# A change to a kernel

A Trainium2 kernel in Tile for eight cores. Each change is traced through the code before it is run; then its result is given, and at the end why.

## The inputs

From the reference program:

~~~python
D_MODEL = 1024
BATCH = 1
SEQ = 256
DEPTH = 1
HEAD_DIM = 64
N_GROUPS = 4
GROUP_WIDTH = D_MODEL // N_GROUPS
H_FOX = GROUP_WIDTH // HEAD_DIM
H_DIFF = GROUP_WIDTH // HEAD_DIM
DIFF_QK_DIM = HEAD_DIM // 2
H_DSA = GROUP_WIDTH // HEAD_DIM
H_IDX = 4
D_IDX = 64
K_SEL_MAX = 256
CONV_CH = GROUP_WIDTH
CONV_WIDTH = 31
Q_BLOCK = 128
NUM_BUCKETS = 32
MAX_DISTANCE = 128
N_BIAS_HEADS = H_DIFF + H_DSA
N_EXPERTS = 32
TOP_K = 4
D_FF = D_MODEL
SWIGLU_LIMIT = 7.0
SWIGLU_ALPHA = 1.702
FORGET_BIAS_INIT = 4.0
DEEPNORM_ALPHA = (2 * DEPTH) ** 0.25
DEEPNORM_BETA = (8 * DEPTH) ** -0.25
LN_EPS = 1e-5
IN_WIDTHS = (GROUP_WIDTH, GROUP_WIDTH, GROUP_WIDTH, H_FOX,
             GROUP_WIDTH, GROUP_WIDTH, GROUP_WIDTH,
             GROUP_WIDTH, GROUP_WIDTH, GROUP_WIDTH, H_IDX * D_IDX, D_IDX, H_IDX,
             2 * CONV_CH)
N_IN = sum(IN_WIDTHS)
SPLIT_POINTS = tuple(sum(IN_WIDTHS[:i + 1]) for i in range(len(IN_WIDTHS) - 1))
V_SLOTS = (2, 6, 9)
F_SLOT = 3
~~~

The reference program's inputs, by name, type and shape, before any split over the cores:

~~~text
x: bfloat16 [1, 256, 1024]
rel_bias: bfloat16 [32, 8]
w_in: bfloat16 [1, 1024, 3144]
forget_b: bfloat16 [1, 4]
diff_lambda: bfloat16 [1, 4, 32]
diff_norm_g: bfloat16 [1, 64]
conv_w: bfloat16 [1, 31, 256]
conv_b: bfloat16 [1, 256]
conv_ln_g: bfloat16 [1, 256]
conv_ln_b: bfloat16 [1, 256]
w_out: bfloat16 [1, 1024, 1024]
ln1_g: bfloat16 [1, 1024]
ln1_b: bfloat16 [1, 1024]
router_w: bfloat16 [1, 1024, 32]
router_b: bfloat16 [1, 32]
w_gu: bfloat16 [1, 32, 1024, 2048]
b_gu: bfloat16 [1, 32, 2048]
w_down: bfloat16 [1, 32, 1024, 1024]
b_down: bfloat16 [1, 32, 1024]
ln2_g: bfloat16 [1, 1024]
ln2_b: bfloat16 [1, 1024]
~~~

## The kernel

This version passes the check below. Parts that the changes do not touch are left out, as marked.

~~~python
import math
import ml_dtypes
import numpy as np
import concourse.bass as bass
import concourse.tile as tile
from concourse import mybir
BF = mybir.dt.bfloat16
F32 = mybir.dt.float32
ALU = mybir.AluOpType
ACT = mybir.ActivationFunctionType
AX = mybir.AxisListType
GROUPS = [list(range(8))]
# ... lines 13 to 15 left out
CAP = 64
NBF = ml_dtypes.bfloat16
# ... lines 18 to 22 left out
def input_shard_spec():
    c8 = ("core_a", "core_b", "hbm")
    return {
# ... lines 26 to 30 left out
        "b_gu": (None, "core_a", ("core_b", "hbm")),
# ... lines 32 to 34 left out
def _bucket(dist):
    n = np.maximum(dist, 0)
    nf = np.maximum(n, 1).astype(np.float32)
    large = 16 + (np.log(nf / np.float32(16)) / np.float32(math.log(8.0)) * np.float32(16)).astype(np.int32)
    return np.where(n < 16, n, np.minimum(large, 31))
def _tables():
    ident = np.eye(128, dtype=np.float32)
    oh = np.zeros((2, 32, 512), np.float32)
    mask = np.zeros((2, 128, 256), np.float32)
    for b in range(2):
        j = np.arange(384)
# ... lines 46 to 48 left out
        oh[b, bk[ok], j[ok]] = 1.0
        oh[b, 0, j[~ok]] = 1.0
        mask[b] = NEG * (np.arange(256)[None, :] > 128 * b + 127 - np.arange(128)[:, None])
    rs = np.zeros((128, 2, 32), np.float32)
    for p in range(128):
        for w in range(2):
            rs[p, w, 16 * w + p % 16] = 1.0
    i4 = np.zeros((128, 32), np.float32)
    for p in range(128):
        i4[p, p % 32] = 1.0
    return ident, oh, mask, rs, i4
def kernel(tc: tile.TileContext, ins: dict, outs: list) -> None:
    nc = tc.nc
# ... lines 62 to 68 stand in the diff
    own_np = np.zeros((8, 128, 2, 32), np.float32)
    for r in range(8):
        for a in range(16):
            for u in range(2):
                own_np[r, 16 * r + a, u, 16 * u + a] = 1.0
    t_own = nc.inline_tensor(own_np.reshape(8, 128, 64).astype(NBF), name="t_own")
    t_mask = nc.inline_tensor(mask_np.astype(NBF), name="t_mask")
    bias_dram = nc.dram_tensor("bias_rows", [2, 512], BF)
    pid = nc.partition_id()
    h = pid // 2
    blk = pid % 2
    grp = pid // 4
    nc.scalar.preload_act_table_set("natural_log_exp_and_others")
    def rsqrt(o, i, bias):
        nc.scalar.activation(out=o, in_=i, func=ACT.Ln, bias=bias)
        nc.scalar.activation(out=o, in_=o, func=ACT.Exp, scale=-0.5)
    with tc.sbuf_pool(name="const", bufs=1) as cp, tc.sbuf_pool(name="wts", bufs=9) as wp:
        with tc.sbuf_pool(name="front", bufs=1) as fp:
# ... lines 87 to 107 stand in the diff
            wh = fp.tile([128, 8, 9, 64], BF, name="wh")
            slots = [(8, DK), (7, DQ), (2, FK), (3, SK), (0, FQ), (1, SQ), (4, FV), (5, SV), (6, DV)]
            for n, (i, base) in enumerate(slots):
                nc.sync.dma_start(out=wh[:, :, i, :], in_=w_in[:, :, bass.ds(base + h * 64, 64)])
            cwr = fp.tile([32, 32], BF, name="cwr")
            nc.vector.memset(cwr[:], 0.0)
            nc.gpsimd.dma_start(out=cwr[0:31, :], in_=ins["conv_w"][0])
            wf = fp.tile([128, 8, 1], BF, name="wf")
            nc.gpsimd.dma_start(out=wf[:], in_=w_in[:, :, bass.ds(FF + h, 1)])
            cb = fp.tile([128, 32], BF, name="cb")
            nc.gpsimd.dma_start(out=cb[:], in_=ins["conv_b"][0:1, :].to_broadcast([128, 32]))
            fb = fp.tile([128, 1], BF, name="fb")
            nc.gpsimd.dma_start(out=fb[:], in_=ins["forget_b"][0:1, 0:1].to_broadcast([128, 1]))
            wo = fp.tile([64, 12, 128], BF, name="wo")
            nc.sync.dma_start(out=wo[:], in_=ins["w_out"][0][0:768, :].rearrange("(s p) c -> p s c", p=64))
            woc = fp.tile([128, 2, 128], BF, name="woc")
            nc.sync.dma_start(out=woc[:], in_=ins["w_out"][0][768:1024, :].rearrange("(s p) c -> p s c", p=128))
            wg_t, wd_t, pieces = [], [], []
            for e in range(16):
                a = wp.tile([128, 8, 512], BF, name="wg")
                d = wp.tile([128, 2, 1024], BF, name="wd", bufs=7)
                wg_t.append(a)
                wd_t.append(d)
            issued = []
            def sync_dep(i, on):
                tc.add_manual_dep(i.ins, on.ins.name, mybir.DependencyInfo(mybir.DependencyClass.Sync, mybir.DependencyReason.DATA), reason="weights queue")
            def load_weights(n, after=None):
                for _ in range(n):
                    j = len(issued)
                    e, part = j // 3, j % 3
                    if part < 2:
                        src = ins["w_gu"][0, e].rearrange("(k p) c -> p k c", p=128)[:, 4 * part:4 * part + 4, :]
                        dm = nc.sync.dma_start(out=wg_t[e][:, 4 * part:4 * part + 4, :], in_=src)
                    else:
                        dm = nc.sync.dma_start(out=wd_t[e][:], in_=ins["w_down"][0, e].rearrange("(k p) c -> p k c", p=128))
                    if j >= 3:
                        sync_dep(dm, issued[j - 3])
                    if after is not None:
# ... lines 146 to 152 stand in the diff
            ones = cp.tile([128, 128], BF, name="ones")
            nc.vector.memset(ones[:], 1.0)
            eps = cp.tile([128, 1], F32, name="eps")
            nc.vector.memset(eps[:], EPS)
            epsd = cp.tile([128, 1], F32, name="epsd")
            nc.vector.memset(epsd[:], 64 * EPS)
            onesf = cp.tile([128, 128], F32, name="onesf")
            nc.vector.memset(onesf[:], 1.0)
            x1T = cp.tile([128, 8, 256], BF, name="x1T")
# ... lines 162 to 191 stand in the diff
                    for kk in range(2):
                        for u in range(2):
                            nc.tensor.transpose(tp[:, kk, u, :], xs[:, u, (k + kk) * 128:(k + kk + 1) * 128], ident)
                    eng = nc.vector.tensor_copy if (k // 2) % 2 == 0 else nc.scalar.copy
                    eng(out=xT[:, k:k + 2, :], in_=tp[:].rearrange("p a u c -> p a (u c)"))
                xq = fp.tile([128, 8, 128], BF, name="xq")
                nc.vector.tensor_copy(out=xq[:, :, ::-1], in_=xT[:, :, bass.ds(blk * 128, 128)])
                def proj(w, mov, m, n, tag="pj", bufs=2):
                    p = ps(tag, [m, n], bufs=bufs)
# ... lines 201 to 205 left out
                for i in range(2):
                    p = proj(lambda k: wi[:, k, i * 128:(i + 1) * 128], lambda k: xq[:, k, :], 128, 128)
                    nc.scalar.copy(out=iqT[:, i, :], in_=p[:])
                ikT = fp.tile([128, 256], BF, name="ikT")
                p = ps("pj", [128, 256], bufs=2)
# ... lines 211 to 214 left out
                iw = fp.tile([128, 4], F32, name="iw")
                p = proj(lambda k: xq[:, k, :], lambda k: wi[:, k, 320:324], 128, 4)
                nc.vector.tensor_copy(out=iw[:], in_=p[:])
                sc_ps = [ps("big", [128, 2, 256], bufs=2) for _ in range(2)]
                rel_s = fp.tile([128, 4, 256], F32, name="rel_s")
                for hh in range(4):
                    r = 64 * (hh % 2)
                    nc.tensor.matmul(sc_ps[hh % 2][:, hh // 2, :], iqT[r:r + 64, hh // 2, :], ikT[r:r + 64, :], start=True, stop=True)
# ... lines 223 to 229 stand in the diff
                for r in range(8):
                    nc.vector.max(out=m8[:], in_=sco[:])
# ... lines 232 to 237 stand in the diff
                nc.scalar.activation(out=th[:], in_=th[:], func=ACT.Exp, scale=-1.0)
                h4 = fp.tile([128, 28 + 256 + 4], BF, name="h4")
                nc.gpsimd.memset(h4[:], 0.0)
                nc.scalar.activation(out=th[:], in_=th[:], func=ACT.Ln, bias=1.0)
                nc.scalar.activation(out=th[:], in_=th[:], func=ACT.Exp, scale=-1.0)
                nc.vector.tensor_tensor(out=h4[0:32, 28:284], in0=p[0:32, :], in1=th[:], op=ALU.mult)
                for j in range(1, 4):
                    nc.gpsimd.tensor_copy(out=h4[32 * j:32 * j + 32, 28 + j:28 + j + 256], in_=h4[0:32, 28:284])
                cl = fp.tile([128, 8, 32], BF, name="cl")
                cwp = ps("sm", [32, 32], BF, bufs=2)
                nc.tensor.transpose(cwp[:], cwr[:], ident[0:32, 0:32])
                cwt = fp.tile([128, 8], BF, name="cwt")
                nc.vector.memset(cwt[:], 0.0)
                for j in range(4):
                    g0 = 1 if j == 3 else 0
                    r0 = 2 - j + 4 * g0
                    nc.vector.tensor_copy(out=cwt[32 * j:32 * j + 32, g0:8], in_=cwp[:, r0:31:4])
                nc.gpsimd.tensor_tensor(out=cl[:], in0=i4.unsqueeze(1).to_broadcast([128, 8, 32]),
                                        in1=cwt[:].unsqueeze(2).to_broadcast([128, 8, 32]), op=ALU.mult)
                cps = ps("sm", [128, 2, 32], bufs=2)
# ... lines 258 to 262 left out
                nc.vector.tensor_tensor(out=cmine[:], in0=cps[:], in1=cb[:].unsqueeze(1).to_broadcast([128, 2, 32]), op=ALU.add)
                call = fp.tile([128, 2, 256], BF, name="call")
                with tc.collective(replica_groups=GROUPS, shared_outs=[call[:]], sems=1) as cc:
                    cc.remote_dma_broadcast_einops(call[:], cmine[:], remote_sem=cc.sems[0], repeat="R p u f -> S p u (R f)")
                    cc.wait_inc(cc.sems[0], 16, acquire=[call[:]])
                rw = cp.tile([128, 8, 32], BF, name="rw")
                rwv = ins["router_w"][0].rearrange("(k p) e -> p k e", p=128)
                nc.gpsimd.dma_start(out=rw[:, :, 0:16], in_=rwv[:, :, bass.ds(grp * 16, 16)])
                nc.gpsimd.dma_start(out=rw[:, :, 16:32], in_=rwv[:, :, bass.ds(16 - grp * 16, 16)])
# ... lines 272 to 279 stand in the diff
                l2b = cp.tile([32, 1024], BF, name="l2b")
                ownb = fp.tile([128, 64], BF, name="ownb")
                nc.gpsimd.dma_start(out=ownb[:], in_=t_own[bass.ds(pid, 1), :, :].rearrange("o r c -> (o r) c"))
                own = fp.tile([128, 2, 32], F32, name="own")
                nc.gpsimd.tensor_copy(out=own[:].rearrange("p u c -> p (u c)"), in_=ownb[:])
                r1g = cp.tile([32, 1024], BF, name="r1g")
                r1b = cp.tile([32, 1024], BF, name="r1b")
                nc.gpsimd.dma_start(out=r1g[:], in_=ins["ln1_g"][0:1, :].to_broadcast([32, 1024]))
                nc.gpsimd.dma_start(out=r1b[:], in_=ins["ln1_b"][0:1, :].to_broadcast([32, 1024]))
                nc.gpsimd.dma_start(out=l2g[:], in_=ins["ln2_g"][0:1, :].to_broadcast([32, 1024]))
                nc.gpsimd.dma_start(out=l2b[:], in_=ins["ln2_b"][0:1, :].to_broadcast([32, 1024]))
                kT = fp.tile([128, 256], BF, name="kT")
                p = proj(lambda k: whf[:, k, 128:256], lambda k: xT[:, k, :], 128, 256)
                nc.scalar.copy(out=kT[:], in_=p[:])
                qT = fp.tile([128, 128], BF, name="qT")
                p = proj(lambda k: whf[:, k, 0:128], lambda k: xq[:, k, :], 128, 128)
                nc.scalar.activation(out=qT[:], in_=p[:], func=ACT.Copy, scale=0.125)
                dkT = fp.tile([64, 256], BF, name="dkT")
                p = proj(lambda k: wh[:, k, 8, :], lambda k: xT[:, k, :], 64, 256)
                nc.scalar.copy(out=dkT[:], in_=p[:])
                dqT = fp.tile([64, 128], BF, name="dqT")
                p = proj(lambda k: wh[:, k, 7, :], lambda k: xq[:, k, :], 64, 128)
                nc.scalar.activation(out=dqT[:], in_=p[:], func=ACT.Copy, scale=32 ** -0.5)
                v = fp.tile([128, 2, 3, 64], BF, name="v")
                ff = fp.tile([128, 2], F32, name="ff")
                for u in range(2):
                    p = ps("pj", [128, 193], bufs=2)
# ... lines 307 to 310 left out
                    nc.scalar.copy(out=v[:, u, :, :], in_=p[:, 0:192].rearrange("p (s c) -> p s c", s=3))
                    nc.vector.tensor_scalar(out=ff[:, u:u + 1], in0=p[:, 192:193], scalar1=fb[:], scalar2=None, op0=ALU.add)
                ab = fp.tile([128, 2], F32, name="ab")
                nc.scalar.activation(out=ab[:], in_=ff[:], func=ACT.Abs)
                nc.scalar.activation(out=ab[:], in_=ab[:], func=ACT.Exp, scale=-1.0)
                nc.scalar.activation(out=ab[:], in_=ab[:], func=ACT.Ln, bias=1.0)
                sp = fp.tile([128, 2], F32, name="sp")
                nc.vector.tensor_scalar(out=sp[:], in0=ff[:], scalar1=-1.0, scalar2=0.0, op0=ALU.mult, op1=ALU.max)
                nc.vector.tensor_tensor(out=sp[:], in0=sp[:], in1=ab[:], op=ALU.add)
                spb = fp.tile([128, 2, 128], F32, name="spb")
                for u in range(2):
                    nc.vector.tensor_scalar(out=spb[:, u, :], in0=onesf[:], scalar1=sp[:, u:u + 1], scalar2=None, op0=ALU.mult)
                pp = ps("sm", [128, 32], BF, bufs=2)
                nc.tensor.transpose(pp[:], prow[:], ident[0:32, 0:32])
                prm = cp.tile([128, 32], F32, name="prm")
                nc.scalar.copy(out=prm[:], in_=pp[:])
                send = fp.tile([64, 3, 128], BF, name="send")
                def softmax_rows(s_ap, pname):
                    nm = fp.tile([128, 1], F32, name=pname + "m")
                    nc.vector.tensor_reduce(out=nm[:], in_=s_ap, axis=AX.X, op=ALU.max, negate=True)
                    pr = fp.tile([128, 256], BF, name=pname + "p")
                    sm = fp.tile([128, 1], F32, name=pname + "s")
                    nc.scalar.activation(out=pr[:], in_=s_ap, func=ACT.Exp, bias=nm[:], accum_out=sm[:])
                    rc = fp.tile([128, 1], F32, name=pname + "r")
                    nc.vector.reciprocal(out=rc[:], in_=sm[:])
                    return pr, rc
                def pv(pn, vi, name):
                    tp = ps("sm", [128, 2, 128], BF, bufs=2)
                    for u in range(2):
                        nc.tensor.transpose(tp[:, u, :], pn[:, u * 128:(u + 1) * 128], flip)
                    pT = fp.tile([128, 2, 128], BF, name=name + "T")
                    nc.scalar.copy(out=pT[:], in_=tp[:])
                    y = ps("pj", [64, 128], bufs=2)
                    for u in range(2):
                        nc.tensor.matmul(y[:], v[:, u, vi, :], pT[:, u, :], start=u == 0, stop=u == 1)
# ... lines 346 to 352 stand in the diff
                nc.vector.tensor_scalar(out=pr[:], in0=pr[:], scalar1=rc[:], scalar2=None, op0=ALU.mult)
                y = pv(pr, 0, "fx")
                nc.scalar.copy(out=send[:, 0, :], in_=y[:])
                prs = []
                for m in range(2):
                    s = ps("sc", [128, 256], bufs=2)
                    nc.tensor.matmul(s[:], dqT[32 * m:32 * m + 32, :], dkT[32 * m:32 * m + 32, :], start=True, stop=False)
                    nc.tensor.matmul(s[:], ident, bias[0][:], start=False, stop=False)
                    nc.tensor.matmul(s[:], ident, mask[:], start=False, stop=True)
                    prs.append(softmax_rows(s[:], f"df{m}"))
                (p0, r0), (p1, r1) = prs
                nc.vector.tensor_scalar(out=r1[:], in0=r1[:], scalar1=nlam[:], scalar2=None, op0=ALU.mult)
                nc.vector.tensor_scalar(out=p1[:], in0=p1[:], scalar1=r1[:], scalar2=None, op0=ALU.mult)
                pd = fp.tile([128, 256], BF, name="pd")
                nc.vector.scalar_tensor_tensor(out=pd[:], in0=p0[:], scalar=r0[:], in1=p1[:], op0=ALU.mult, op1=ALU.add)
                y = pv(pd, 2, "df")
                yd = fp.tile([64, 128], F32, name="yd")
                nc.scalar.copy(out=yd[:], in_=y[:])
                ysq = fp.tile([64, 128], BF, name="ysq")
                nc.scalar.activation(out=ysq[:], in_=y[:], func=ACT.Square)
                msq = ps("pj", [64, 128], bufs=2)
# ... lines 374 to 377 left out
                nc.vector.tensor_scalar(out=dngf[:], in0=prm[0:64, 20:21], scalar1=6.4, scalar2=None, op0=ALU.mult)
                nc.vector.scalar_tensor_tensor(out=send[:, 1, :], in0=yd[:], scalar=dngf[:], in1=rms[:], op0=ALU.mult, op1=ALU.mult)
                s = ps("sc", [128, 256], bufs=2)
                nc.tensor.matmul(s[:], qT[64:128, :], kT[64:128, :], start=True, stop=False)
                nc.tensor.matmul(s[:], ident, bias[1][:], start=False, stop=False)
                nc.tensor.matmul(s[:], ident, mask[:], start=False, stop=False)
                nc.tensor.matmul(s[:], ident, sel[:], start=False, stop=True)
                pr, rc = softmax_rows(s[:], "sx")
                nc.vector.tensor_scalar(out=pr[:], in0=pr[:], scalar1=rc[:], scalar2=None, op0=ALU.mult)
                y = pv(pr, 1, "sx")
                ysent = nc.scalar.copy(out=send[:, 2, :], in_=y[:])
                yall = fp.tile([64, 8, 3, 128], BF, name="yall")
                with tc.collective(replica_groups=GROUPS, shared_outs=[yall[:]], sems=1) as cc:
                    cc.remote_dma_broadcast_einops(yall[:], send[:], remote_sem=cc.sems[0], repeat="R p s f -> S p R s f")
                    cc.wait_inc(cc.sems[0], 16, acquire=[yall[:]])
                xn = fp.tile([128, 2, 256], BF, name="xn")
                for u in range(2):
# ... lines 395 to 399 left out
                    nc.vector.tensor_scalar(out=xn[:, u, :], in0=call[:, u, :], scalar1=mv[:, 0:1], scalar2=mv[:, 1:2], op0=ALU.subtract, op1=ALU.mult)
                yc = fp.tile([128, 2, 256], BF, name="yc")
                for c in range(2):
                    tp = ps("sm", [128, 2, 128], BF, bufs=2)
                    for u in range(2):
                        nc.tensor.transpose(tp[:, u, :], xn[:, u, c * 128:(c + 1) * 128], ident)
                    lin = fp.tile([128, 256], F32, name=f"lin{c}")
                    nc.vector.tensor_scalar(out=lin[:], in0=tp[:].rearrange("p u c -> p (u c)"), scalar1=prm[:, 16 + c:17 + c], scalar2=prm[:, 18 + c:19 + c], op0=ALU.mult, op1=ALU.add)
                    tn = fp.tile([128, 256], F32, name=f"tn{c}")
                    nc.vector.tensor_scalar(out=tn[:], in0=lin[:], scalar1=-40.0, scalar2=None, op0=ALU.max)
                    nc.scalar.activation(out=tn[:], in_=tn[:], func=ACT.Exp, scale=-1.0)
                    nc.scalar.activation(out=tn[:], in_=tn[:], func=ACT.Ln, bias=1.0)
                    nc.scalar.activation(out=tn[:], in_=tn[:], func=ACT.Exp, scale=-1.0)
                    nc.vector.tensor_tensor(out=yc[:, c, :], in0=lin[:], in1=tn[:], op=ALU.mult)
                load_weights(3, ysent)
                zp = ps("pj", [128, 2, 128], bufs=2)
                for u in range(2):
                    for c in range(2):
                        nc.tensor.matmul(zp[:, u, :], yc[:, c, u * 128:(u + 1) * 128], woc[:, c, :], start=c == 0, stop=False)
                    for n in range(12):
                        kind, hh = n // 4, n % 4
                        nc.tensor.matmul(zp[:, u, :], yall[:, 2 * hh + u, kind, :], wo[:, kind * 4 + hh, :], start=False, stop=n == 11)
                z = fp.tile([128, 2, 128], F32, name="z")
                zd = nc.vector.scalar_tensor_tensor(out=z[:], in0=xs[:, :, bass.ds(pid * 128, 128)], scalar=ALPHA, in1=zp[:], op0=ALU.mult, op1=ALU.add)
                zall = fp.tile([128, 2, 8, 128], F32, name="zall")
                with tc.collective(replica_groups=GROUPS, shared_outs=[zall[:]], sems=1) as cc:
                    cc.remote_dma_broadcast_einops(zall[:], z[:], remote_sem=cc.sems[0], repeat="R p u f -> S p u R f")
                    cc.wait_inc(cc.sems[0], 16, acquire=[zall[:]])
                load_weights(48 - len(issued), zd)
                zres = cp.tile([32, 1024], F32, name="zres")
                for c in range(2):
                    zo = ps("sc", [32, 512], bufs=2)
                    for u in range(2):
                        nc.tensor.matmul(zo[:], own[:, u, :], zall[:, u, 4 * c:4 * c + 4, :].rearrange("p r f -> p (r f)"), start=u == 0, stop=u == 1)
                    nc.scalar.copy(out=zres[:, c * 512:(c + 1) * 512], in_=zo[:])
                xh = cp.tile([128, 2, 1024], BF, name="xh")
                for u in range(2):
# ... lines 437 to 442 left out
                    nc.vector.tensor_scalar(out=xh[:, u, :], in0=zall[:, u, :, :].rearrange("p r f -> p (r f)"), scalar1=mv[:, 0:1], scalar2=mv[:, 1:2], op0=ALU.subtract, op1=ALU.mult)
                for k in range(0, 8, 2):
                    tp = ps("big", [128, 2, 2, 128], BF, bufs=2)
                    for kk in range(2):
                        for u in range(2):
                            nc.tensor.transpose(tp[:, kk, u, :], xh[:, u, (k + kk) * 128:(k + kk + 1) * 128], ident)
                    for kk in range(2):
                        i, o = tp[:, kk, :, :].rearrange("p u c -> p (u c)"), x1T[:, k + kk, :]
                        if kk == 0:
                            nc.vector.tensor_scalar(out=o, in0=i, scalar1=prm[:, k:k + 1], scalar2=prm[:, 8 + k:9 + k], op0=ALU.mult, op1=ALU.add)
                        else:
                            nc.scalar.activation(out=o, in_=i, func=ACT.Identity, scale=prm[:, k + 1:k + 2], bias=prm[:, 9 + k:10 + k])
                gates = cp.tile([128, 2, 32], F32, name="gates")
                msk = fp.tile([128, 2, 16], BF, name="msk")
                lgs = fp.tile([128, 2, 36], F32, name="lgs")
                nc.vector.memset(lgs[:], 3e38)
                for w in range(2):
                    lg = ps("sm", [128, 32], bufs=2)
                    for k in range(8):
                        nc.tensor.matmul(lg[:], x1T[:, k, w * 128:(w + 1) * 128], rw[:, k, :], start=k == 0, stop=False)
# ... lines 463 to 467 left out
                    nc.vector.tensor_scalar(out=nv[:], in0=t8[:, 0:1], scalar1=-1.0, scalar2=None, op0=ALU.mult)
# ... lines 469 to 472 left out
                    nc.scalar.activation(out=ex[:], in_=lgs[:, w, 0:32], func=ACT.Exp, bias=nv[:])
                    gs = fp.tile([128, 1], F32, name=f"gs{w}")
                    nc.vector.scalar_tensor_tensor(out=ex[:], in0=mk[:, 0:32], scalar=-2.9e38, in1=ex[:], op0=ALU.is_lt, op1=ALU.mult, accum_out=gs[:])
                    nc.vector.reciprocal(out=gs[:], in_=gs[:])
                    nc.vector.tensor_scalar(out=gates[:, w, :], in0=ex[:], scalar1=gs[:], scalar2=None, op0=ALU.mult)
                    nc.vector.tensor_scalar(out=msk[:, w, :], in0=mk[:, 0:16], scalar1=-2.9e38, scalar2=None, op0=ALU.is_lt)
                pps = ps("sm", [128, 3, 16], bufs=2)
                nc.tensor.matmul(pps[:, 0, :], tri, msk[:, 0, :], start=True, stop=True)
                nc.tensor.matmul(pps[:, 1, :], ones[:], msk[:, 0, :], start=True, stop=False)
                nc.tensor.matmul(pps[:, 1, :], tri, msk[:, 1, :], start=False, stop=True)
# ... lines 483 to 495 stand in the diff
            g16 = cp.tile([128, 2, 16], BF, name="g16")
            nc.vector.tensor_copy(out=g16[:], in_=gates[:, :, 0:16])
            gtp = pm.tile([16, 2, 128], BF, tag="g", name="gtp", bufs=2)
            for w in range(2):
                nc.tensor.transpose(gtp[:, w, :], g16[:, w, :], ident)
            nc.vector.tensor_scalar(out=gT[:], in0=gtp[:], scalar1=0.25, scalar2=None, op0=ALU.mult)
# ... lines 502 to 560 stand in the diff
                for c in range(2):
# ... lines 562 to 591 stand in the diff
            rmv = lp.tile([32, 2], F32, name="rmv")
            nc.vector.bn_aggr(out=rmv[:], in_=rst_[:])
            rsqrt(rmv[:, 1:2], rmv[:, 1:2], eps[0:32, :])
            nc.scalar.preload_act_table_set("exp_and_others")
            nc.vector.tensor_scalar(out=zres[:], in0=zres[:], scalar1=rmv[:, 0:1], scalar2=rmv[:, 1:2], op0=ALU.subtract, op1=ALU.mult)
            nc.gpsimd.tensor_tensor(out=zres[:], in0=zres[:], in1=r1g[:], op=ALU.mult)
            nc.gpsimd.tensor_tensor(out=zres[:], in0=zres[:], in1=r1b[:], op=ALU.add)
# ... lines 599 to 614 stand in the diff
            nc.scalar.copy(out=part[:, 1, :], in_=acc[:, 1, :])
            got = lp.tile([128, 2, 1024], BF, name="got")
            with tc.collective(replica_groups=GROUPS, shared_outs=[got[:]], sems=1) as cc:
                cc.remote_dma_broadcast_einops(got[:], part[:], remote_sem=cc.sems[0], rearrange="R (S a) w f -> S (R a) w f")
                cc.wait_inc(cc.sems[0], 16, acquire=[got[:]])
            zf = [pm.tile([32, 512], F32, tag="gu", name="zf", bufs=2) for _ in range(2)]
            for c in range(2):
                for t in range(2):
                    nc.tensor.matmul(zf[c][:], ident[0:32, 0:32], res[:, t, c * 512:(c + 1) * 512], start=t == 0, stop=False)
                for w in range(2):
                    nc.tensor.matmul(zf[c][:], rst[:, w, :], got[:, w, c * 512:(c + 1) * 512], start=False, stop=w == 1)
            st = lp.tile([32, 2, 6], F32, name="fst")
            for c in range(2):
                nc.vector.bn_stats(out=st[:, c, :], in_=zf[c][:])
            mv = lp.tile([32, 2], F32, name="fmv")
            nc.vector.bn_aggr(out=mv[:], in_=st[:])
            rsqrt(mv[:, 1:2], mv[:, 1:2], eps[0:32, :])
            zn = lp.tile([32, 1024], F32, name="zn")
            for c in range(2):
                nc.vector.tensor_scalar(out=zn[:, c * 512:(c + 1) * 512], in0=zf[c][:], scalar1=mv[:, 0:1], scalar2=mv[:, 1:2], op0=ALU.subtract, op1=ALU.mult)
            nc.vector.tensor_tensor(out=zn[:], in0=zn[:], in1=l2g[:], op=ALU.mult)
            fin = lp.tile([32, 1024], BF, name="fin")
            nc.vector.tensor_tensor(out=fin[:], in0=zn[:], in1=l2b[:], op=ALU.add)
            fall = lp.tile([32, 8, 1024], BF, name="fall")
            with tc.collective(replica_groups=GROUPS, shared_outs=[fall[:]], sems=1) as cc:
                cc.remote_dma_broadcast_einops(fall[:], fin[:], remote_sem=cc.sems[0], repeat="R p f -> S p R f")
# ... lines 641 to 644 left out
~~~

## The check

Each version is built for the chip and then run in the instruction-level simulator with its race detector on. The run must end, and the outputs must be finite and agree with the reference within bounds. A version can fail by a data race, a semaphore race, a deadlock, NaN or inf, wrong values, a read of memory that it has not written, or a refusal by the build. The simulator fills memory that was never written with NaN and refuses most reads of bytes that still belong to an earlier tile. Tile gives a tile its slot at its first write; tiles of one tag take their slots in the order in which the code first writes them, while other ready work may be reordered; a deadlock over slots is found when the kernel is built.

## Change 1, to the kernel above

~~~diff
--- before.py
+++ after.py
@@ -62,7 +62,7 @@
     out = outs[0]
     ident_np, oh_np, mask_np, rs_np, i4_np = _tables()
     tri = (np.arange(128)[:, None] < np.arange(128)[None, :]).astype(np.float32)
-    slot = np.broadcast_to(np.arange(CAP) - 128.0, (128, CAP))
+    slot = np.broadcast_to(np.arange(256) - 256.0, (128, 256))
     consts = np.concatenate([ident_np, ident_np[:, ::-1], i4_np, rs_np.reshape(128, 64), tri, slot], axis=1)
     t_const = nc.inline_tensor(consts.astype(NBF), name="t_const")
     t_oh = nc.inline_tensor(oh_np.astype(NBF), name="t_oh")
@@ -87,21 +87,21 @@
             xs = fp.tile([128, 2, 1024], BF, name="xs")
             xv = ins["x"][0].rearrange("(u p) d -> p u d", p=128)
             nc.sync.dma_start(out=xs[:, 0, :], in_=xv[:, 0, :])
-            ct = cp.tile([128, 480 + CAP], BF, name="ct")
+            ct = cp.tile([128, 736], BF, name="ct")
             nc.scalar.dma_start(out=ct[:], in_=t_const[:, :])
             ident, flip, i4 = ct[:, 0:128], ct[:, 128:256], ct[:, 256:288]
             rst = ct[:, 288:352].rearrange("p (w c) -> p w c", w=2)
-            tri, slot = ct[:, 352:480], ct[:, 480:480 + CAP]
+            tri, slot = ct[:, 352:480], ct[:, 480:736]
             nc.sync.dma_start(out=xs[:, 1, :], in_=xv[:, 1, :])
             w_in = ins["w_in"][0].rearrange("(k p) c -> p k c", p=128)
             wi = fp.tile([128, 8, 324], BF, name="wi")
             nc.sync.dma_start(out=wi[:], in_=w_in[:, :, IQ:IQ + 324])
             oh = fp.tile([32, 512], BF, name="oh")
-            nc.scalar.dma_start(out=oh[:], in_=t_oh[bass.ds(blk, 1), :, :].rearrange("o r c -> (o r) c"))
+            nc.gpsimd.dma_start(out=oh[:], in_=t_oh[bass.ds(blk, 1), :, :].rearrange("o r c -> (o r) c"))
             rel = fp.tile([32, 2], BF, name="rel")
             nc.gpsimd.dma_start(out=rel[:].unsqueeze(2), in_=ins["rel_bias"].rearrange("b (t h) -> b t h", t=2)[:, :, bass.ds(h, 1)])
             mask = fp.tile([128, 256], BF, name="mask")
-            nc.scalar.dma_start(out=mask[:], in_=t_mask[bass.ds(blk, 1), :, :].rearrange("o r c -> (o r) c"))
+            nc.gpsimd.dma_start(out=mask[:], in_=t_mask[bass.ds(blk, 1), :, :].rearrange("o r c -> (o r) c"))
             wc = fp.tile([128, 8, 64], BF, name="wc")
             nc.sync.dma_start(out=wc[:, :, 0:32], in_=w_in[:, :, bass.ds(CU + pid * 32, 32)])
             nc.sync.dma_start(out=wc[:, :, 32:64], in_=w_in[:, :, bass.ds(CU + 256 + pid * 32, 32)])
@@ -146,7 +146,7 @@
                         sync_dep(dm, after)
                         after = None
                     issued.append(dm)
-            load_weights(13)
+            load_weights(7)
             ut = fp.tile([128, 2, 256], F32, name="ut")
             nc.gpsimd.memset(ut[:], 1.0)
             nc.gpsimd.affine_select(out=ut[:], in_=ut[:], pattern=[[-128, 2], [1, 256]], compare_op=ALU.is_ge, fill=0.0, base=0, channel_multiplier=-1)
@@ -162,30 +162,6 @@
             with tc.psum_pool(name="pf", bufs=1) as pf:
                 def ps(tag, shape, dt=F32, bufs=None):
                     return pf.tile(shape, dt, tag=tag, name=tag, bufs=bufs or 1)
-                bps = ps("sm", [2, 512], bufs=2)
-                nc.tensor.matmul(bps[:], rel[:], oh[:], start=True, stop=True)
-                brow = fp.tile([2, 512], BF, name="brow")
-                nc.vector.tensor_copy(out=brow[:], in_=bps[:])
-                nc.gpsimd.dma_start(out=bias_dram[:, :], in_=brow[:])
-                bias = []
-                for i in range(2):
-                    t = fp.tile([128, 256], BF, name=f"bias{i}")
-                    nc.gpsimd.dma_start(out=t[:], in_=bass.AP(bias_dram, i * 512, [[1, 128], [1, 256]]))
-                    bias.append(t)
-                bias.append(mask)
-                dl = fp.tile([128, 4, 32], BF, name="dl")
-                nc.gpsimd.dma_start(out=dl[:], in_=ins["diff_lambda"][0:1, :, :].to_broadcast([128, 4, 32]))
-                prow = fp.tile([32, 128], BF, name="prow")
-                nc.gpsimd.memset(prow[:], 0.0)
-                for src, r0, n, w in (("ln1_g", 0, 8, 128), ("ln1_b", 8, 8, 128), ("conv_ln_g", 16, 2, 128), ("conv_ln_b", 18, 2, 128), ("diff_norm_g", 20, 1, 64)):
-                    nc.gpsimd.dma_start(out=prow[r0:r0 + n, 0:w], in_=ins[src][0].rearrange("(r c) -> r c", c=w))
-                lp2 = fp.tile([128, 2, 32], F32, name="lp2")
-                nc.vector.tensor_tensor(out=lp2[:], in0=dl[:, 0::2, :], in1=dl[:, 1::2, :], op=ALU.mult)
-                ls = fp.tile([128, 2], F32, name="ls")
-                nc.vector.tensor_reduce(out=ls[:], in_=lp2[:], axis=AX.X, op=ALU.add)
-                nc.scalar.activation(out=ls[:], in_=ls[:], func=ACT.Exp)
-                nlam = fp.tile([128, 1], F32, name="nlam")
-                nc.vector.scalar_tensor_tensor(out=nlam[:], in0=ls[:, 1:2], scalar=-0.2, in1=ls[:, 0:1], op0=ALU.add, op1=ALU.subtract)
                 xT = fp.tile([128, 8, 256], BF, name="xT")
                 for k in range(0, 8, 2):
                     tp = ps("big", [128, 2, 2, 128], BF, bufs=2)
@@ -223,7 +199,7 @@
                 for i in range(2):
                     nc.scalar.activation(out=rel_s[:, 2 * i:2 * i + 2, :], in_=sc_ps[i][:], func=ACT.Relu)
                 sco = fp.tile([128, 256], F32, name="sco")
-                nc.vector.scalar_tensor_tensor(out=sco[:], in0=rel_s[:, 0, :], scalar=iw[:, 0:1], in1=bias[2][:], op0=ALU.mult, op1=ALU.add)
+                nc.vector.scalar_tensor_tensor(out=sco[:], in0=rel_s[:, 0, :], scalar=iw[:, 0:1], in1=mask[:], op0=ALU.mult, op1=ALU.add)
                 for hh in range(1, 4):
                     nc.vector.scalar_tensor_tensor(out=sco[:], in0=rel_s[:, 2 * (hh % 2) + hh // 2, :], scalar=iw[:, hh:hh + 1], in1=sco[:], op0=ALU.mult, op1=ALU.add)
                 m8 = fp.tile([128, 8], F32, name="m8")
@@ -232,6 +208,29 @@
                     nc.vector.match_replace(out=sco[:], in_to_replace=m8[:], in_values=sco[:], imm_value=-3e38)
                 sel = fp.tile([128, 256], BF, name="sel")
                 nc.vector.tensor_scalar(out=sel[:], in0=sco[:], scalar1=-2.9e38, scalar2=NEG, op0=ALU.is_gt, op1=ALU.mult)
+                bps = ps("sm", [2, 512], bufs=2)
+                nc.tensor.matmul(bps[:], rel[:], oh[:], start=True, stop=True)
+                brow = fp.tile([2, 512], BF, name="brow")
+                nc.vector.tensor_copy(out=brow[:], in_=bps[:])
+                nc.gpsimd.dma_start(out=bias_dram[:, :], in_=brow[:])
+                bias = []
+                for i in range(2):
+                    t = fp.tile([128, 256], BF, name=f"bias{i}")
+                    nc.gpsimd.dma_start(out=t[:], in_=bass.AP(bias_dram, i * 512, [[1, 128], [1, 256]]))
+                    bias.append(t)
+                dl = fp.tile([128, 4, 32], BF, name="dl")
+                nc.gpsimd.dma_start(out=dl[:], in_=ins["diff_lambda"][0:1, :, :].to_broadcast([128, 4, 32]))
+                prow = fp.tile([32, 128], BF, name="prow")
+                nc.gpsimd.memset(prow[:], 0.0)
+                for src, r0, n, w in (("ln1_g", 0, 8, 128), ("ln1_b", 8, 8, 128), ("conv_ln_g", 16, 2, 128), ("conv_ln_b", 18, 2, 128), ("diff_norm_g", 20, 1, 64)):
+                    nc.gpsimd.dma_start(out=prow[r0:r0 + n, 0:w], in_=ins[src][0].rearrange("(r c) -> r c", c=w))
+                lp2 = fp.tile([128, 2, 32], F32, name="lp2")
+                nc.vector.tensor_tensor(out=lp2[:], in0=dl[:, 0::2, :], in1=dl[:, 1::2, :], op=ALU.mult)
+                ls = fp.tile([128, 2], F32, name="ls")
+                nc.vector.tensor_reduce(out=ls[:], in_=lp2[:], axis=AX.X, op=ALU.add)
+                nc.scalar.activation(out=ls[:], in_=ls[:], func=ACT.Exp)
+                nlam = fp.tile([128, 1], F32, name="nlam")
+                nc.vector.scalar_tensor_tensor(out=nlam[:], in0=ls[:, 1:2], scalar=-0.2, in1=ls[:, 0:1], op0=ALU.add, op1=ALU.subtract)
                 p = proj(lambda k: wc[:, k, :], lambda k: xT[:, k, :], 64, 256)
                 th = fp.tile([32, 256], F32, name="th")
                 nc.vector.tensor_scalar(out=th[:], in0=p[32:64, :], scalar1=-40.0, scalar2=None, op0=ALU.max)
@@ -272,8 +271,9 @@
                 rb = cp.tile([1, 32], BF, name="rb")
                 nc.gpsimd.dma_start(out=rb[:, 0:16], in_=ins["router_b"][:, bass.ds(grp * 16, 16)])
                 nc.gpsimd.dma_start(out=rb[:, 16:32], in_=ins["router_b"][:, bass.ds(16 - grp * 16, 16)])
-                bgu = cp.tile([16, 512], BF, name="bgu")
-                nc.gpsimd.dma_start(out=bgu[:], in_=ins["b_gu"][0])
+                bgu = cp.tile([128, 512], BF, name="bgu")
+                nc.gpsimd.memset(bgu[:], 0.0)
+                nc.gpsimd.dma_start(out=bgu[0:16, :], in_=ins["b_gu"][0])
                 bdn = cp.tile([16, 1024], BF, name="bdn")
                 nc.gpsimd.dma_start(out=bdn[:], in_=ins["b_down"][0])
                 l2g = cp.tile([32, 1024], BF, name="l2g")
@@ -346,7 +346,7 @@
                     return y
                 s = ps("sc", [128, 256], bufs=2)
                 nc.tensor.matmul(s[:], qT[0:64, :], kT[0:64, :], start=True, stop=False)
-                nc.tensor.matmul(s[:], ident, bias[2][:], start=False, stop=False)
+                nc.tensor.matmul(s[:], ident, mask[:], start=False, stop=False)
                 for u in range(2):
                     nc.tensor.matmul(s[:], spb[:, u, :], ut[:, u, :], start=False, stop=u == 1)
                 pr, rc = softmax_rows(s[:], "fx")
@@ -483,13 +483,13 @@
                 nc.tensor.matmul(pps[:, 2, :], ones[:], msk[:, 0, :], start=True, stop=False)
                 nc.tensor.matmul(pps[:, 2, :], ones[:], msk[:, 1, :], start=False, stop=True)
                 posm = cp.tile([128, 2, 16], BF, name="posm")
-                nc.vector.scalar_tensor_tensor(out=posm[:], in0=pps[:, 0:2, :], scalar=-128.0, in1=msk[:], op0=ALU.add, op1=ALU.mult)
-                cnt = cp.tile([1, 16], mybir.dt.int32, name="cnt")
-                nc.vector.tensor_copy(out=cnt[:], in_=pps[0:1, 2, :])
+                nc.vector.scalar_tensor_tensor(out=posm[:], in0=pps[:, 0:2, :], scalar=-256.0, in1=msk[:], op0=ALU.add, op1=ALU.mult)
+                cmax = cp.tile([1, 8], F32, name="cmax")
+                nc.vector.tensor_reduce(out=cmax[:], in_=pps[0:1, 2, :].rearrange("p (j i) -> p j i", i=2), axis=AX.X, op=ALU.max)
+                cnt = cp.tile([1, 8], mybir.dt.int32, name="cnt")
+                nc.vector.tensor_copy(out=cnt[:], in_=cmax[:])
                 gh = cp.tile([128, 2, 16], F32, name="gh")
                 nc.vector.tensor_scalar(out=gh[:], in0=gates[:, :, 0:16], scalar1=0.5, scalar2=None, op0=ALU.mult)
-                gov = cp.tile([128, 2, 16], F32, name="gov")
-                nc.vector.scalar_tensor_tensor(out=gov[:], in0=pps[:, 0:2, :], scalar=float(CAP), in1=gh[:], op0=ALU.is_ge, op1=ALU.mult)
         with tc.psum_pool(name="pm", bufs=1) as pm, tc.sbuf_pool(name="moe", bufs=3) as mp, tc.sbuf_pool(name="late", bufs=1) as lp:
             acc = pm.tile([128, 2, 1024], F32, name="acc")
             gT = cp.tile([16, 2, 128], BF, name="gT")
@@ -502,59 +502,49 @@
             for w in range(2):
                 for c in range(2):
                     nc.tensor.matmul(acc[:, w, c * 512:(c + 1) * 512], gT[:, w, :], bdn[:, c * 512:(c + 1) * 512], start=True, stop=False)
-            S = lp.tile([128, 2, 16, CAP], BF, name="S")
-            SG = lp.tile([128, 2, 16, CAP], BF, name="SG")
-            xg_t = {}
-            def gather(q):
-                es = slice(4 * q, 4 * q + 4)
-                for u in range(2):
-                    nc.vector.tensor_tensor(out=S[:, u, es, :], in0=posm[:, u, es].unsqueeze(2).to_broadcast([128, 4, CAP]),
-                                            in1=slot.unsqueeze(1).to_broadcast([128, 4, CAP]), op=ALU.is_equal)
-                    nc.gpsimd.tensor_tensor(out=SG[:, u, es, :], in0=S[:, u, es, :], in1=gh[:, u, es].unsqueeze(2).to_broadcast([128, 4, CAP]), op=ALU.mult)
-                xg = mp.tile([128, 8, 4, CAP], BF, name="xg")
-                for k in range(0, 8, 2):
-                    gp = pm.tile([128, 2, 4 * CAP], F32, tag="g", name="gp", bufs=2)
-                    for kk in range(2):
+            def onehot(S, SG, es, p):
+                n = es.stop - es.start
+                for u in range(2):
+                    nc.vector.tensor_tensor(out=S[:, u, :, :], in0=posm[:, u, es].unsqueeze(2).to_broadcast([128, n, CAP]),
+                                            in1=slot[:, CAP * p:CAP * p + CAP].unsqueeze(1).to_broadcast([128, n, CAP]), op=ALU.is_equal)
+                    nc.gpsimd.tensor_tensor(out=SG[:, u, :, :], in0=S[:, u, :, :], in1=gh[:, u, es].unsqueeze(2).to_broadcast([128, n, CAP]), op=ALU.mult)
+            def gather(S, xg, n):
+                per = 512 // (n * CAP)
+                for k in range(0, 8, per):
+                    gp = pm.tile([128, per, n * CAP], F32, tag="g", name="gp", bufs=2)
+                    for kk in range(per):
                         for u in range(2):
-                            nc.tensor.matmul(gp[:, kk, :], xh[:, u, (k + kk) * 128:(k + kk + 1) * 128], S[:, u, es, :].rearrange("p e c -> p (e c)"), start=u == 0, stop=u == 1)
-                    for kk in range(2):
-                        i, o = gp[:, kk, :], xg[:, k + kk, :, :].rearrange("p e c -> p (e c)")
-                        if kk == 0:
-                            nc.vector.tensor_scalar(out=o, in0=i, scalar1=prm[:, k:k + 1], scalar2=prm[:, 8 + k:9 + k], op0=ALU.mult, op1=ALU.add)
+                            nc.tensor.matmul(gp[:, kk, :], xh[:, u, (k + kk) * 128:(k + kk + 1) * 128], S[:, u, :, :].rearrange("p e c -> p (e c)"), start=u == 0, stop=u == 1)
+                    for kk in range(per):
+                        i, o, c = gp[:, kk, :], xg[:, k + kk, :, :].rearrange("p e c -> p (e c)"), k + kk
+                        if kk % 2 == 0:
+                            nc.vector.tensor_scalar(out=o, in0=i, scalar1=prm[:, c:c + 1], scalar2=prm[:, 8 + c:9 + c], op0=ALU.mult, op1=ALU.add)
                         else:
-                            nc.scalar.activation(out=o, in_=i, func=ACT.Identity, scale=prm[:, k + 1:k + 2], bias=prm[:, 9 + k:10 + k])
-                xg_t[q] = xg
-            def swiglu(gate, up_in, o, shape, gain=None):
-                g = mp.tile(shape, F32, name="g")
-                nc.vector.tensor_scalar(out=g[:], in0=gate, scalar1=7.0, scalar2=None, op0=ALU.min)
-                th = mp.tile(shape, F32, name="th")
-                nc.scalar.activation(out=th[:], in_=g[:], func=ACT.Tanh, scale=0.851)
-                up = mp.tile(shape, F32, name="up")
-                nc.vector.tensor_scalar(out=up[:], in0=up_in, scalar1=7.0, scalar2=-7.0, op0=ALU.min, op1=ALU.max)
-                nc.vector.scalar_tensor_tensor(out=up[:], in0=up[:], scalar=1.0, in1=g[:], op0=ALU.add, op1=ALU.mult)
-                if gain is None:
-                    nc.vector.scalar_tensor_tensor(out=o, in0=th[:], scalar=1.0, in1=up[:], op0=ALU.add, op1=ALU.mult)
-                else:
-                    nc.vector.tensor_scalar(out=th[:], in0=th[:], scalar1=1.0, scalar2=gain, op0=ALU.add, op1=ALU.mult)
-                    nc.vector.tensor_tensor(out=o, in0=up[:], in1=th[:], op=ALU.mult)
-            h_t = {}
-            def first(j):
+                            nc.scalar.activation(out=o, in_=i, func=ACT.Identity, scale=prm[:, c:c + 1], bias=prm[:, 8 + c:9 + c])
+            def first(j, xg, x0):
                 gu = pm.tile([128, 2, 4, CAP], F32, tag="gu", name="gu", bufs=2)
                 for i in range(2):
                     e = 2 * j + i
                     for q in range(4):
                         t, mt = q // 2, q % 2
                         cols = slice(256 * mt + t, 256 * mt + 256, 2)
-                        nc.tensor.matmul(gu[:, i, q, :], bgu[:, cols], ident[0:16, e:e + 1].to_broadcast([16, CAP]), start=True, stop=False)
+                        nc.tensor.matmul(gu[:, i, q, :], bgu[:, cols], ident[:, e:e + 1].to_broadcast([128, CAP]), start=True, stop=False)
                         for k in range(8):
-                            nc.tensor.matmul(gu[:, i, q, :], wg_t[e][:, k, cols], xg_t[e // 4][:, k, e % 4, :], start=False, stop=k == 7)
+                            nc.tensor.matmul(gu[:, i, q, :], wg_t[e][:, k, cols], xg[:, k, x0 + i, :], start=False, stop=k == 7)
                 hb = mp.tile([128, 2, 2, CAP], BF, name="hb")
-                swiglu(gu[:, :, 0:2, :], gu[:, :, 2:4, :], hb[:], [128, 2, 2, CAP])
-                h_t[j] = hb
-            def second(j, last):
+                g = mp.tile([128, 2, 2, CAP], F32, name="g")
+                nc.vector.tensor_scalar(out=g[:], in0=gu[:, :, 0:2, :], scalar1=7.0, scalar2=None, op0=ALU.min)
+                th = mp.tile([128, 2, 2, CAP], F32, name="th")
+                nc.scalar.activation(out=th[:], in_=g[:], func=ACT.Tanh, scale=0.851)
+                up = mp.tile([128, 2, 2, CAP], F32, name="up")
+                nc.vector.tensor_scalar(out=up[:], in0=gu[:, :, 2:4, :], scalar1=7.0, scalar2=-7.0, op0=ALU.min, op1=ALU.max)
+                nc.vector.scalar_tensor_tensor(out=up[:], in0=up[:], scalar=1.0, in1=g[:], op0=ALU.add, op1=ALU.mult)
+                nc.vector.scalar_tensor_tensor(out=hb[:], in0=th[:], scalar=1.0, in1=up[:], op0=ALU.add, op1=ALU.mult)
+                return hb
+            def second(j, hb, SG, s0, last=False):
                 gps = pm.tile([128, 2, 128], BF, tag="g", name="gps", bufs=2)
                 for u in range(2):
-                    nc.tensor.transpose(gps[:, u, :], SG[:, u, 2 * j:2 * j + 2, :].rearrange("p e c -> p (e c)"), ident)
+                    nc.tensor.transpose(gps[:, u, :], SG[:, u, s0:s0 + 2, :].rearrange("p e c -> p (e c)"), ident)
                 G = mp.tile([128, 2, 128], BF, name="G")
                 nc.scalar.copy(out=G[:], in_=gps[:])
                 ysb = mp.tile([128, 1024], BF, name="ysb")
@@ -562,30 +552,22 @@
                     yp = pm.tile([128, 512], F32, tag="g", name="yp", bufs=2)
                     for f in range(2):
                         for i in range(2):
-                            nc.tensor.matmul(yp[64 * i:64 * i + 64, :], h_t[j][:, i, f, :], wd_t[2 * j + i][:, f, c * 512:(c + 1) * 512], start=f == 0, stop=f == 1)
+                            nc.tensor.matmul(yp[64 * i:64 * i + 64, :], hb[:, i, f, :], wd_t[2 * j + i][:, f, c * 512:(c + 1) * 512], start=f == 0, stop=f == 1)
                     (nc.scalar.copy, nc.vector.tensor_copy)[c](out=ysb[:, c * 512:(c + 1) * 512], in_=yp[:])
                 for c in range(2):
                     for u in range(2):
                         nc.tensor.matmul(acc[:, u, c * 512:(c + 1) * 512], G[:, u, :], ysb[:, c * 512:(c + 1) * 512], start=False, stop=last)
-            def overflow(e):
-                n = nc.values_load(cnt[0:1, e:e + 1], min_val=0, max_val=256)
-                with tc.If(n > CAP):
-                    for w in range(2):
-                        gu = pm.tile([128, 512], F32, tag="gu", name="gu", bufs=2)
-                        nc.tensor.matmul(gu[:], ident[0:16, e:e + 1].to_broadcast([16, 128]), bgu[:], start=True, stop=False)
-                        for k in range(8):
-                            nc.tensor.matmul(gu[:], x1T[:, k, w * 128:(w + 1) * 128], wg_t[e][:, k, :], start=False, stop=k == 7)
-                        guv = gu[:].rearrange("p (f t) -> p f t", t=2)
-                        hh = mp.tile([128, 256], BF, name="hh")
-                        swiglu(guv[:, :, 0], guv[:, :, 1], hh[:], [128, 256], gov[:, w, e:e + 1])
-                        tp = pm.tile([128, 2, 128], BF, tag="g", name="tp", bufs=2)
-                        for f in range(2):
-                            nc.tensor.transpose(tp[:, f, :], hh[:, f * 128:(f + 1) * 128], ident)
-                        hT = mp.tile([128, 2, 128], BF, name="hT")
-                        nc.scalar.copy(out=hT[:], in_=tp[:])
-                        for c in range(2):
-                            for f in range(2):
-                                nc.tensor.matmul(acc[:, w, c * 512:(c + 1) * 512], hT[:, f, :], wd_t[e][:, f, c * 512:(c + 1) * 512], start=False, stop=False)
+            def more(j, p):
+                with tc.If(nmax[j] > CAP * p):
+                    Sx = mp.tile([128, 2, 2, CAP], BF, name="Sx", bufs=1)
+                    SGx = mp.tile([128, 2, 2, CAP], BF, name="SGx", bufs=1)
+                    onehot(Sx, SGx, slice(2 * j, 2 * j + 2), p)
+                    xgx = mp.tile([128, 8, 2, CAP], BF, name="xgx", bufs=1)
+                    gather(Sx, xgx, 2)
+                    hb = first(j, xgx, 0)
+                    second(j, hb, SGx, 0)
+                    if CAP * (p + 1) < 256:
+                        more(j, p + 1)
             rst_ = lp.tile([32, 2, 6], F32, name="rst_")
             for c in range(2):
                 nc.vector.bn_stats(out=rst_[:, c, :], in_=zres[:, c * 512:(c + 1) * 512])
@@ -599,16 +581,28 @@
             res = lp.tile([32, 2, 1024], BF, name="res")
             nc.gpsimd.tensor_scalar(out=res[:, 0, :], in0=zres[:], scalar1=ALPHA, scalar2=None, op0=ALU.mult)
             nc.vector.scalar_tensor_tensor(out=res[:, 1, :], in0=zres[:], scalar=ALPHA, in1=res[:, 0, :], op0=ALU.mult, op1=ALU.subtract)
-            gather(0)
-            first(0)
+            nmax = [nc.values_load(cnt[0:1, j:j + 1], min_val=0, max_val=256) for j in range(8)]
+            S_t, SG_t, xg_t = [], [], []
+            def quad(q):
+                S = mp.tile([128, 2, 4, CAP], BF, name="S")
+                SG = mp.tile([128, 2, 4, CAP], BF, name="SG")
+                onehot(S, SG, slice(4 * q, 4 * q + 4), 0)
+                xg = mp.tile([128, 8, 4, CAP], BF, name="xg", bufs=2)
+                gather(S, xg, 4)
+                SG_t.append(SG)
+                xg_t.append(xg)
+            quad(0)
+            hbs = [first(0, xg_t[0], 0)]
             for j in range(8):
                 if j % 2 == 0 and j < 6:
-                    gather(j // 2 + 1)
+                    quad(j // 2 + 1)
                 if j < 7:
-                    first(j + 1)
-                for i in range(2):
-                    overflow(2 * j + i)
-                second(j, j == 7)
+                    hbs.append(first(j + 1, xg_t[(j + 1) // 2], 2 * ((j + 1) % 2)))
+                if j == 7:
+                    more(j, 1)
+                second(j, hbs[j], SG_t[j // 2], 2 * (j % 2), j == 7)
+                if j < 7:
+                    more(j, 1)
             nc.scalar.preload_act_table_set("natural_log_exp_and_others")
             part = lp.tile([128, 2, 1024], BF, name="part")
             nc.vector.tensor_copy(out=part[:, 0, :], in_=acc[:, 0, :])
~~~

### Trace

1. The hunks in order.
 - `slot` table: `arange(256) - 256.0`, width 256. `ct` goes from 544 to 736 columns and the slice becomes `480:736`.
 - `oh` and `mask` loads move from `nc.scalar` to `nc.gpsimd`.
 - `load_weights(13)` becomes 7.
 - The bias, `dl`, `prow` and `nlam` block moves from before `xT` to after `sel`. `bias[2]` becomes `mask` in two places.
 - `bgu` becomes [128, 512], zeroed, then loaded on 16 rows.
 - `posm` uses -256. `cnt` becomes [1, 8] from `cmax`. `gov` is removed.
 - `S` and `SG` move from `lp` to `mp` per quad. `gather`, `first` and `second` take arguments. `overflow` is replaced by nested `more`.
 - The main loop gets `nmax`, `quad` and a new order. Tags touched include S, SG, xg, Sx, SGx, xgx, hb, g, th, up, gu.

2. Does the constant table line up? 128+128+32+64+128+256 = 736, which equals `ct`, and slot starts at 128+128+32+64+128 = 480. The values -256 to -1 are integers of at most 256 in magnitude, so bf16 holds them exactly. `ct` grows by 384 bytes a partition.

3. Are the one-hot positions right? `tri` is exclusive, so `pps[:, 0]` and `pps[:, 1]` hold 0 to 255. `(pps - 256) * msk` gives -256 to -1 for chosen tokens and 0 for the rest. No slot value is 0, so unchosen tokens match nothing. Pass p compares with `slot[:, 64*p:64*p+64]`, which are positions 64p to 64p+63. The four passes cover 256, each token once.

4. Is the count right? `pps[0:1, 2, :]` is the total per expert; viewed as (j i) with i=2 and max over X, it gives eight pair maxima, matching experts 2j and 2j+1 in `first`. The operand is a VectorE read of PSUM, one input, output to SBUF: legal. `cnt` is int32, written whole by the copy before `values_load`. `nmax[j] > 64p` is true exactly when either expert has a token at position 64p. Nesting is monotone: a count above 128 is above 64. Recursion: p=1 gives 128<256, p=2 gives 192<256, p=3 gives 256<256 false. It ends at p=3.

5. Moved front block: is anything read before its new write? `sco` reads `mask`, loaded earlier. `fx` reads `mask`; `bias[0]` and `bias[1]` are read in the diff and sx heads; `pp` reads `prow`; `r1` reads `nlam`. All come after the `sel` lines. `bps` is [2, 512] F32, one bank of tag "sm", copied to `brow` before `cwp` needs a slot. The DRAM round trip through `bias_dram` keeps its write before its two reads; its tracking by Tile is unaltered. No later printed line uses `bias[2]`.

6. `mask` and `oh` on the GpSimd queue: plain copies with a register offset, as `rel` and `ownb` do. The Trainium skill's DMA page says issuing engines all run on the same 16 engines and completion is by semaphore; Tile supplies that wait for the matmul on `oh` and the vector read of `mask`. Closed.

7. `bgu`: memset of 128 rows, then a DMA to rows 0:16, ordered by Tile as overlapping writes. The matmul takes K=128: `bgu[:, cols]` is 128 columns and `ident[:, e:e+1]` broadcast to 64. Only row e contributes; rows 16 to 127 are zero, not NaN. Shapes agree with `gu[:, i, q, :]` of [128, 64].

8. PSUM. acc 4 banks, "g" 2, "gu" 2: eight. `gather(S, xg, 4)`: per = 512/256 = 2, gp 2 KiB. `gather(Sx, xgx, 2)`: per = 4, gp [128, 4, 128], 2 KiB, k = 0 and 4. Does a start flag inside one gp bank harm a neighbour? The Trainium skill's PSUM page says start clears bits, not data, over the bank; each kk group is complete before the next starts, so nothing is lost. The same holds for the eight groups of `gu`. acc gets start only in the `bdn` matmuls; every `second` uses start=False. At j=7 `more` runs before `second(..., last=True)`, so the stop comes last.

9. Indices of the main loop. Before: quad(0), first(0). j=0: quad(1), first(1, xg_t[0], 2). j=1: first(2, xg_t[1], 0). j=4: quad(3), first(5, xg_t[2], 2). j=6: first(7, xg_t[3], 2). j=7: no first. `second(j)` takes SG_t[j//2] at 2*(j%2). All lists are filled in time.

10. Slot cycles. xg has 2: quad(2) at j=2 needs xg_0, last read by first(1) at j=0. quad(3) at j=4 needs xg_1, last read by first(3) at j=2. SG has 3: quad(3) needs SG_0, last read by second(1). No cycle.

11. hb has 3. At j=0 hb_1 is live and hb_0 ends with second(0), before more(0, 1). Could three nested passes run out? Each pass's hb ends with its own `second`, ahead of the inner `tc.If`. Passes p=1, 2, 3 need one slot at a time beside hb_1, and slots come from a free pool. At j=7 only hb_7 is held. Sx, SGx and xgx have one slot each: last reads are in that pass's gather, second and first, all before the inner If, so p=2 can take them. "g" inside `second`: gps, yp, yp needs gps copied to G first, which precedes.

12. Weights. wg has 9 slots and wd 7. second(j) needs wd 2j+1, which needs wd 2j-6, pair j-3, finished with more(j-3). first(j+1) needs wg 2j+3, which needs wg 2j-6, pair j-3 again. In the written order wd 2j+2 also comes ahead of wg 2j+3, needing 2j-5, still pair j-3. No wait points forward. Calls: 7, then 3 after `ysent`, then 38 after `zd`; total 48, and issued[j-3] exists throughout.

13. Numerics of padded columns: S is zero there, so xg is the LN1 bias, finite; SG is zero, so the contribution is zero. All rows of G and ysb are written. Activation functions inside the Ifs are Identity, Tanh and copy, under `exp_and_others`. GpSimd now works inside an If; its multiply reads SBUF only.

14. Space in bytes: S and SG leave lp (-8192) and enter mp (+6144); Sx, SGx, xgx +3072; xg -4096; hh and hT -3072. Net is a decrease in `mp` and `lp`. `nmax` holds eight register values through the loop; the printed lines show no limit on them.

15. Forecast: no fault was followed to a failure. The riskiest new access is the nested one-buffer tiles and hb in `more`, closed by `second(j, hb, SGx, 0)` standing before `more(j, p + 1)`. The residual risk is builder behaviour with three nested Ifs and eight held values.

Verdict before the run: it passes the check (chance of passing: 77 in 100).

### Result

The version deadlocked.

~~~text
concourse.bass_interp.DeadlockException: Deadlock detected!
Tile wd_165 (needed by I-702, InstDMACopy from kernel.py::142) is waiting for a slot of tag 'wd' (without tag= or offset=, a tile's tag is its name) of pool 'wts' (bufs=7); all of that tag's slots are held by wd_151, wd_153, wd_155, wd_157, wd_159, wd_161, wd_163.
Tile wg_168 (needed by I-706, InstDMACopy from kernel.py::140) is waiting for a slot of tag 'wg' (without tag= or offset=, a tile's tag is its name) of pool 'wts' (bufs=9); all of that tag's slots are held by wg_150, wg_152, wg_154, wg_156, wg_158, wg_160, wg_162, wg_164, wg_166.
Tile SG_3258 (needed by I-3260, InstTensorTensor from kernel.py::510) is waiting for a slot of tag 'SG' (without tag= or offset=, a tile's tag is its name) of pool 'moe' (bufs=3); all of that tag's slots are held by SG_1116, SG_2187, SG_999.
Tile hb_1361 (needed by I-1254, BassTileConditionalBlock from kernel.py::561) is waiting for a slot of tag 'hb' (without tag= or offset=, a tile's tag is its name) of pool 'moe' (bufs=3); only 1 of that tag's slots is held (by hb_1223), but this control-flow block can't start until as many are free as its body uses.
If the tiles on a line above must be live at the same time, raise bufs= for their tag or give some of them another tag.
Core 0, ins I-705, InstDMACopy from kernel.py::142 deadlocked waiting for instruction I-702, InstDMACopy from kernel.py::142 to complete in instruction I-705
Core 0, ins I-708, InstDMACopy from kernel.py::142 deadlocked waiting for instruction I-705, InstDMACopy from kernel.py::142 to complete in instruction I-708
Core 0, ins I-709, InstDMACopy from kernel.py::140 deadlocked waiting for instruction I-706, InstDMACopy from kernel.py::140 to complete in instruction I-709
Core 0, ins I-710, InstDMACopy from kernel.py::140 deadlocked waiting for instruction I-707, InstDMACopy from kernel.py::140 to complete in instruction I-710
[cut]
~~~

## Trying a fix

The `hb` line names a conditional block that cannot start although only `hb_1223` is held, so two of three slots are free. The block opened by `more(0, 1)` contains passes 1, 2 and 3, because `more(j, p + 1)` is nested. Each pass writes one `hb`, so the body uses three, and the block waits for three before entry. Step 11 counted one at a time. `hb_1223` is from `first(1, ...)`, issued before the block and read by `second(1, ...)` after it. The ordering of `more` behind `first(j + 1, ...)` and the nesting set this off. The `SG`, `wd` and `wg` lines are later work behind it; the message is cut. A repair needs three slots beside the held one. `g`, `th`, `up`, `G` and `ysb` carry nothing across the block.

~~~diff
--- before.py
+++ after.py
@@ -532,5 +532,5 @@
                         for k in range(8):
                             nc.tensor.matmul(gu[:, i, q, :], wg_t[e][:, k, cols], xg[:, k, x0 + i, :], start=False, stop=k == 7)
-                hb = mp.tile([128, 2, 2, CAP], BF, name="hb")
+                hb = mp.tile([128, 2, 2, CAP], BF, name="hb", bufs=4)
                 g = mp.tile([128, 2, 2, CAP], F32, name="g")
                 nc.vector.tensor_scalar(out=g[:], in0=gu[:, :, 0:2, :], scalar1=7.0, scalar2=None, op0=ALU.min)
~~~

Four `hb` slots leave three free while the next pair's tile is held, and at j=7 only that pair's own tile is held. The cost is 512 bytes a partition, against a net decrease of several thousand in the change. `Sx`, `SGx` and `xgx` have one slot for three nested uses, yet the printed message does not name them. What remains is a fault hidden behind the first, in the nested blocks or the eight held values. Chance of passing: 77 in 100.

The patched version passed the check.

The run confirms that one more `hb` slot lets the build finish and the check pass; the patched version was not run on a chip. The patch cures the fault for the check: it adds slots, not order, and gives up 512 bytes a partition and no part of the change. It does not show the smallest count that a block asks for when its tag has fewer slots than the body has tiles. The sentence "A repair needs three slots beside the held one" holds only for a repair that keeps the order and the shared tag; the message also offers another tag for some of the tiles. No other printed place needs mending.

## Why change 1 failed

A conditional block is scheduled as one unit, so its slots must be free before it starts. Tiles of tag `"g"` are first written in code order, so `second(1, ...)` cannot run ahead of `more(0, 1)`, whose body writes that tag too; the slot it would free never comes. Before the change `overflow` wrote `hh` and `hT`, never `hb`, so `h_t[j + 1]` could stay live across it.

On a chip. The build stops while the instructions are being ordered, so no program exists and nothing reaches a chip.

The trace in hindsight. Step 11 went wrong. It found `hb_1` live across the block, then assumed "Passes p=1, 2, 3 need one slot at a time beside hb_1, and slots come from a free pool". That treats the block as if its tiles took slots one after another while it ran. With three slots in the tag, the block has to find all three free. The line "At j=7 only hb_7 is held" misses the same clash: `second(7, ...)` comes after `more(7, 1)`.

Step 15 picked the right function, but called its `hb` closed because `second` precedes the inner `more`, which does not lower what the outermost block asks for at its start. The one-slot tags `Sx`, `SGx` and `xgx` are different: nothing outside the block holds them, and the patched version passes with them unchanged.

Step 10's "No cycle" and step 12's "No wait points forward" are right for the tags they count; the block's wait for `hb` lies outside both. The sums of steps 10, 12 and 14 hold.

To carry over. When code moved into a conditional block shares a tile tag with tiles live across it, add the slots that the whole body, nested blocks included, uses to those held outside, and compare with `bufs`.
